# A change to a kernel

A Trainium2 kernel in Tile. Each change is traced through the code before it is run; then its result is given, and at the end why.

## The inputs

From the reference program:

~~~python
D_MODEL = 1024
BATCH = 1
SEQ = 128
DEPTH = 1
DEC_BATCH = 1
DEC_SEQ = 1024
PAST_LEN = 128
GRID_W = 64
MLA_HEADS = 8
Q_RANK = 384
KV_RANK = 256
NOPE_DIM = 64
ROPE_DIM = 32
MLA_V_DIM = 64
ROPE_BASE = 10000.0
Q_BLOCK = 128
MLA_SCALE = (NOPE_DIM + ROPE_DIM) ** -0.5
MLSTM_HEADS = 4
MLSTM_DK = 128
MLSTM_DV = 256
MLSTM_CHUNK = 64
FFN_HIDDEN = ((8 * D_MODEL // 3 + 255) // 256) * 256
EPS = 1e-6
IN_SIZES = (Q_RANK, KV_RANK, ROPE_DIM,
            MLSTM_HEADS * MLSTM_DK, MLSTM_HEADS * MLSTM_DK, MLSTM_HEADS * MLSTM_DV,
            4 * MLSTM_HEADS, MLSTM_HEADS * MLSTM_DV, 2 * D_MODEL)
N_IN = Q_RANK + KV_RANK + ROPE_DIM + 2 * MLSTM_HEADS * MLSTM_DK + 2 * MLSTM_HEADS * MLSTM_DV + 4 * MLSTM_HEADS + 2 * D_MODEL
kernel_name = "hybrid_mla_mlstm_diffusion_step"
~~~

The reference program's inputs, by name, type and shape:

~~~text
x_prompt: float32 [1, 128, 1024]
x_sample: float32 [1, 1024, 1024]
cache_ckv: float32 [1, 1, 128, 256]
cache_krope: float32 [1, 1, 128, 32]
state_C: float32 [1, 1, 2, 4, 256, 128]
state_n: float32 [1, 1, 2, 4, 128]
state_m: float32 [1, 1, 2, 4]
c: float32 [1, 1024]
c_ctx: float32 [1024]
w_mod: float32 [1, 1024, 6144]
b_mod: float32 [1, 6144]
g_norm_mix: float32 [1, 1024]
w_in: float32 [1, 1024, 5808]
b_gates: float32 [1, 16]
g_q_norm: float32 [1, 384]
w_uq: float32 [1, 384, 768]
g_kv_norm: float32 [1, 256]
w_ukv: float32 [1, 256, 1024]
g_mlstm_norm: float32 [1, 1024]
w_o_mla: float32 [1, 512, 1024]
w_o_mlstm: float32 [1, 1024, 1024]
w_out: float32 [1, 1024, 1024]
g_norm_ffn: float32 [1, 1024]
w_ffn_in: float32 [1, 1024, 5632]
w_ffn_out: float32 [1, 2816, 1024]
g_final: float32 [1024]
~~~

## The kernel

This version passes the check below. Parts that the changes do not touch are left out, as marked.

~~~python
import contextlib
import itertools
import numpy as np
import concourse.bass as bass
import concourse.tile as tile
from concourse import mybir
from concourse.masks import make_identity
F32 = mybir.dt.float32
R32 = mybir.dt.float32r
I32 = mybir.dt.int32
AF = mybir.ActivationFunctionType
ALU = mybir.AluOpType
# ... lines 13 to 15 left out
P = 128
D = 1024
KD = 8
TP = 128
TS = 1024
T = TP + TS
NCH = T // P
CW = 384
CHUNKS = [(i * CW, CW) for i in range(T // CW)]
HM = 4
DK = 128
DV = 256
VW = DV + 1
# ... lines 29 to 32 left out
ROPE = 32
AV = 64
QK = NOPE + ROPE
FFN = 2816
NF = FFN // P
HK = NF // 2
# ... lines 39 to 43 left out
GT = T // 2
HT = GT // 2
# ... lines 46 to 48 left out
class K:
# ... lines 50 to 53 left out
    def nm(self, s):
        self.n += 1
        return f"{s}_{self.n}"
    def hi(self, out, in_, scale=None):
        if scale is None:
            i = self.nc.scalar.activation(out, in_, AF.Copy)
        else:
            i = self.nc.scalar.activation(out, in_, AF.Copy, scale=scale)
        return i.ins
    def lo(self, out, in_, hi):
        return self.nc.vector.tensor_sub(out, in_, f32v(hi)).ins
    PB = {("ps1", "mm"): 6, ("ps1", "mx"): 2,
          ("ps2", "mm"): 2, ("ps2", "p1"): 4, ("ps2", "p3"): 2, ("ps3", "mx"): 3, ("ps3", "st"): 2, ("ps3", "pv"): 2, ("ps3", "mm"): 1, ("ps4", "mm"): 6, ("ps4", "m6"): 2}
    def bank(self, pool, tag):
        return pool.tile([P, 512], F32, name=self.nm(tag), tag=tag, bufs=self.PB[(pool.name, tag)])
    def load_w(self, src, kt, w, bufs=None):
        nc = self.nc
        n = kt * w
        raw = self.wp.tile([P, n], F32, name=self.nm("wr"), tag="wr", bufs=self.wb[0])
        nc.sync.dma_start(raw, src)
        h = self.wp.tile([P, n], R32, name=self.nm("wh"), tag="wo", bufs=self.wb[1])
        l = self.wp.tile([P, n], R32, name=self.nm("wl"), tag="wo", bufs=self.wb[1])
        self.hi(h, raw)
        self.lo(l, raw, h)
        return (h.rearrange("p (k f) -> p k f", k=kt), l.rearrange("p (k f) -> p k f", k=kt))
    def mm3(self, out, lhs, rhs, first, last):
        mm = self.nc.tensor.matmul
        mm(out, lhs[0], rhs[0], start=first, stop=False)
        mm(out, lhs[0], rhs[1], start=False, stop=False)
        self.pe = mm(out, lhs[1], rhs[0], start=False, stop=last).ins
    def gemm_tile(self, w, x, evac, pool, tag, chunks=CHUNKS, m=P, f0=0):
        kt = len(x)
        for ci, (c0, cw) in enumerate(chunks):
            ps = self.bank(pool, tag)
            for k in range(kt):
                self.mm3(ps[:m, :cw], (w[0][:, k, f0:f0 + m], w[1][:, k, f0:f0 + m]),
                         (x[k][0][:, c0:c0 + cw], x[k][1][:, c0:c0 + cw]), k == 0, k == kt - 1)
            evac(ps, c0, cw)
# ... lines 92 to 98 left out
        for _ in range(3):
# ... lines 100 to 103 left out
    def row_rstd(self, rbc, acc, n, pool, pp, tag, chunks=CHUNKS):
        nc = self.nc
        for c0, cw in chunks:
            nt = -(-cw // P)
            at = [min(i * P, cw - P) for i in range(nt)]
            st = self.bank(pp, tag)
            for i in range(nt):
                nc.tensor.matmul(st[:, i:i + 1], acc[:, c0 + at[i]:c0 + at[i] + P], self.ones[:, 0:1],
                                 start=True, stop=True)
            r = self.rsqrt(st[:, :nt], nt, n, pool)
            dg = pool.tile([P, nt, P], F32, name=self.nm("dg"), tag="rs_d")
            for i in range(nt):
                nc.vector.tensor_scalar(dg[:, i, :], self.ident, r[:, i:i + 1], None, op0=ALU.mult)
            bc = self.bank(pp, tag)
            for i in range(nt):
                s = slice(i * P - at[i], P)
                nc.tensor.matmul(bc[:, i * P:i * P + P - s.start], self.ones, dg[:, i, s], start=True, stop=True)
            nc.scalar.copy(rbc[:, c0:c0 + cw], bc[:, :cw])
    def sq_acc(self, acc, x, first, pool, w=T, tag="sq", bufs=None):
        nc = self.nc
        if first:
            nc.scalar.activation(acc, x, AF.Square)
        else:
            s = pool.tile([P, w], F32, name=self.nm("sq"), tag=tag, bufs=bufs)
            nc.scalar.activation(s, x, AF.Square)
            nc.vector.tensor_add(acc, acc, s)
    def modulate(self, raw, t, sc, sh, k):
        nc = self.nc
        nc.vector.tensor_scalar(raw[:, :TP], t[:, :TP], sc[:, k, 0:1], sh[:, k, 0:1], op0=ALU.mult, op1=ALU.add)
        nc.vector.tensor_scalar(raw[:, TP:], t[:, TP:], sc[:, k, 1:2], sh[:, k, 1:2], op0=ALU.mult, op1=ALU.add)
    def build(self):
        tc, nc, a, o = self.tc, self.nc, self.a, self.o
        with tc.tile_pool(name="const", bufs=1) as cp, \
# ... lines 137 to 144 left out
            self.mod2 = cp.tile([P, 4, 8, 2], F32, name="mod2")
            self.A1 = cp.tile([P, 8, 2], F32, name="A1")
            self.A2 = cp.tile([P, 8, 2], F32, name="A2")
# ... lines 148 to 156 left out
    def pool(self, name, **kw):
        return self.tc.tile_pool(name=name, bufs=1, reuse_waits="tile", **kw)
    def dram(self):
# ... lines 160 to 166 left out
        self.d_z = t([24, P, T], F32, name="d_z")
        self.d_hm = t([KD, P, T], F32, name="d_hm")
        self.d_qn = t([HA * NOPE, T], F32, name="d_qn")
        self.d_qr = t([HA * ROPE, T], F32, name="d_qr")
        self.d_ko = t([HA * NOPE, NK], F32, name="d_ko")
        self.d_vo = t([HA, P, NCH + 1, AV], F32, name="d_vo")
        self.d_kpe = t([ROPE, T], F32, name="d_kpe")
        self.d_att = [t([P, 2, T], F32, name=f"d_att{k}") for k in range(4)]
# ... lines 175 to 180 stand in the diff
        raws = []
        def load(i):
            src, kt, w = specs[i]
            raw = self.wp.tile([P, kt * w], F32, name=self.nm("wr"), tag="wr", bufs=self.wb[0])
            self.nc.sync.dma_start(raw, src)
            raws.append(raw)
        for i in range(min(ahead, len(specs))):
            load(i)
        if prime:
            yield
        for i, (_, kt, w) in enumerate(specs):
            if i + ahead < len(specs):
                load(i + ahead)
            h, l = (self.wp.tile([P, kt * w], R32, name=self.nm(n), tag="wo", bufs=self.wb[1]) for n in ("wh", "wl"))
            self.last = self.hi(h, raws[i]), self.lo(l, raws[i], h)
            yield (h.rearrange("p (k f) -> p k f", k=kt), l.rearrange("p (k f) -> p k f", k=kt))
    def push(self, gen):
        self.q.append(gen)
    def tick(self, n=1):
        while n and self.q:
            try:
                next(self.q[0])
                n -= 1
            except StopIteration:
                self.q.pop(0)
    def store(self, *args):
        self.stores.append(args)
    def flush(self, keep=0):
        while len(self.stores) > keep:
# ... lines 210 to 212 left out
    def rows(self, rbc, acc, n, pool, pp, tag):
        nc = self.nc
        W = acc.shape[-1]
# ... lines 216 to 235 left out
        return self.arB.tile(list(shape), dt, name=self.nm(name), tag=f"b{i}")
    def M(self, i, shape, name, dt=F32):
        return self.mp.tile(list(shape), dt, name=self.nm(name), tag=f"m{i}")
    def inputs(self):
        es = contextlib.ExitStack
        rb, ps, mm = es(), es(), es()
# ... lines 242 to 247 left out
        self.wp = self.w2.enter_context(self.pool("w"))
        self.wb = (4, 4)
        self.ub = 5
        pp = self.pp = ps.enter_context(self.tc.tile_pool(name="ps1", bufs=1, space=PSUM, reuse_waits="tile"))
# ... lines 252 to 255 left out
        self.sp = mm.enter_context(self.pool("u"))
# ... lines 257 to 276 left out
    def start(self, vp):
        nc, a, pp = self.nc, self.a, self.pp
        es = contextlib.ExitStack()
        sp = es.enter_context(self.pool("s1"))
# ... lines 281 to 283 left out
        XS = ((4, 2), (3, 12))
        X = [[self.slot(XS[i][j], [P, 4, GT], f"x{i}{j}", F32) for j in range(2)] for i in range(2)]
        xv = lambda k, j: X[k // 4][j][:, k % 4]
        def xload(j):
            for k in range(0, KD, 2):
                nc.sync.dma_start(X[k // 4][j][:, k % 4:k % 4 + 2],
                                  a["xT"][k:k + 2, :, j * GT:(j + 1) * GT].rearrange("k p t -> p k t"))
# ... lines 291 to 314 left out
            rw[f] = self.wp.tile([P, D], F32, name=self.nm("wr"), tag="wr", bufs=self.wb[0])
# ... lines 316 to 333 left out
        ar = self.slot(13, [P, 2, T], "ar", F32)
        acc, rbc = ar[:, 0], ar[:, 1]
        wv, vraw = {}, {}
        def vload(i):
            vraw[i] = self.wp.tile([P, 4 * DV], F32, name=self.nm("wr"), tag="wr", bufs=self.wb[0])
# ... lines 339 to 345 left out
            w = [self.wp.tile([P, 4 * DV], R32, name=self.nm(n), tag="wo", bufs=self.wb[1]) for n in ("wh", "wl")]
# ... lines 347 to 384 left out
        ps = {}
# ... lines 386 to 397 left out
        GA, GB = (0, 1, 2, 3, 5, 6), (7, 8, 4)
# ... lines 399 to 439 left out
                if k < KD - 1:
                    rload(f + 2 + i)
                row(f + i)
            rparams(k)
            for j, g in ((0, G0), (1, G1)):
                modk(k, j)
                vk(g, k)
        copy4(1)
# ... lines 448 to 453 stand in the diff
                    if h == 0 and grp is GA:
                        continue
                    for c in grp:
                        vmm(h, c, k)
                    if grp is GB and k in (3, 7) and h + 1 < HM:
                        loadv(h + 1, k // 4)
# ... lines 460 to 467 stand in the diff
        G = self.nc.gpsimd
        (b11, b12), (b21, b22) = X
        sub = lambda o, x, y: G.tensor_tensor(o, x, y, op=ALU.subtract)
        def split(name, src, i, j):
            h, l = self.slot(i, [P, 4, GT], "th"), self.slot(j, [P, 4, GT], "tl")
            self.hop[name] = (h, l)
            self.hi(h, src)
            yield
            self.lo(l, src, h)
            yield
        t1 = self.slot(7, [P, 4, GT], "t1", F32)
        sub(t1, b12, b11)
        yield
        yield
        yield from split("T1", t1, 4, 5)
        sub(b12, b22, b12)
        yield
        sub(b22, b22, t1)
        yield
        yield
        yield from split("T3", b12, 6, 7)
        t4 = xp.tile([P, 4, GT], F32, name="t4")
        sub(t4, b21, b22)
        yield
        yield
        yield from split("T2", b22, 2, 3)
        yield from split("T4", t4, 12, 13)
    def z_lat(self, x):
# ... lines 496 to 498 left out
        def lat_pair(names, ws, sq, acc):
            def dst(g):
                for nm, s in names:
                    if nm not in R:
                        R[nm] = self.M(s, [P, T], nm)
                return [R[nm][:, col(j, g)] for nm, _ in names for j in range(2)]
            def done(g):
# ... lines 506 to 513 left out
        acc = self.M(2, [P, T], "lacc")
# ... lines 515 to 518 left out
        acc = self.M(2, [P, T], "lacc")
# ... lines 520 to 531 left out
    def z_qk(self, h, x):
        nc, a, pp = self.nc, self.a, self.pp
        t = []
        def dst(g):
            if not t:
                t.extend(self.M(s, [P, T], n) for s, n in zip((0, 1) if h % 2 else (3, 5), ("qr", "kr")))
            return [t[i][:, j * GT + g * HT:j * GT + (g + 1) * HT] for i in range(2) for j in range(2)]
# ... lines 539 to 558 left out
    def z_big(self, p, x):
        nc = self.nc
        z = {}
        def dst(g):
            z[g] = self.M((0, 1)[g] if p % 2 else (3, 5)[g], [P, 2, 2, HT], "zo")
            return [z[g][:, i, j] for i in range(2) for j in range(2)]
        def done(g):
# ... lines 566 to 573 left out
    def background(self):
        nc, a = self.nc, self.a
        W = 512
        ms = self.bp.tile([P, 2, 32, 2], F32, name="ms")
        ws, old = {}, []
        def load(i):
            ws[i] = self.M(4 if i % 2 else 2, [P, 2, W], "wm")
            e, n = i // 16, 2 * (i % 16)
            nc.sync.dma_start(ws[i], a["wm2"][n:n + 2, :, e * W:(e + 1) * W].rearrange("n p k -> p n k"))
        def acc():
# ... lines 584 to 615 left out
        ka, kb, c0, c1 = (t[:, i] for i in range(4))
# ... lines 617 to 621 left out
        nc.gpsimd.tensor_tensor(ka, ka, c0, op=ALU.mult)
# ... lines 623 to 628 left out
    def gates(self):
        nc, a, o, pp = self.nc, self.a, self.o, self.pp
        V, S = nc.vector, nc.scalar
        M = self.M(4, [P, T], "g")
# ... lines 633 to 637 left out
        I, F, A, U, L, Z, N, E = (g() for _ in range(8))
        sel, sm, GB, SB = g(17), g(1, 8), g(2), g(18)
# ... lines 640 to 653 left out
        V.tensor_scalar(F, F, bf, None, op0=ALU.add)
        S.activation(A, F, AF.Abs)
        S.activation(A, A, AF.Exp, scale=-1.0)
        V.tensor_scalar(U, A, 1.0, None, op0=ALU.add)
# ... lines 658 to 663 left out
        V.scalar_tensor_tensor(F, F, 0.0, L, op0=ALU.min, op1=ALU.subtract)
        for r, st, _ in dirs:
            V.tensor_tensor_scan(A[r][:, ::st], self.ones[r], F[r][:, ::st], 0.0, op0=ALU.mult, op1=ALU.add)
        yield
        V.scalar_tensor_tensor(I, I, bi, A, op0=ALU.add, op1=ALU.subtract)
        for r, st, _ in dirs:
            V.tensor_tensor_scan(F[r][:, ::st], Z[r], I[r][:, ::st], NEG, op0=ALU.add, op1=ALU.max)
        nc.gpsimd.memset(GB, 0.0)
        for r, _, e in dirs:
# ... lines 673 to 678 left out
        ps = self.bank(pp, "mx")
        nc.tensor.matmul(ps[0:8, 0:18], sel[:, 9:17], SB, start=True, stop=True)
        V.tensor_copy(gb, ps[0:8, 0:18])
        G, bl = gb[:, 0:9], gb[:, 9:18]
# ... lines 683 to 690 left out
        ps = self.bank(pp, "mx")
        nc.tensor.matmul(ps[0:NR, 0:9], selT, mc, start=True, stop=True)
        V.scalar_tensor_tensor(SB[:, 0:9], ps[0:NR, 0:9], 1.0, sel[:, 0:9], op0=ALU.mult, op1=ALU.mult, accum_out=mr)
        V.tensor_scalar(L, F, mr, None, op0=ALU.max)
# ... lines 695 to 703 left out
        for r, _, e in dirs:
# ... lines 705 to 719 left out
        raw = []
# ... lines 721 to 725 left out
        ld = []
# ... lines 727 to 741 left out
        t, self.half = self.half[:, 1], None
# ... lines 743 to 747 left out
        self.half, self.sn = None, 0
# ... lines 749 to 751 left out
        ws = self.wstream(specs)
        w = next(ws)
        cc, cch, ccl = (self.sp.tile([P, 2, P], dt, name=n, tag="u2", bufs=self.ub)
                        for n, dt in (("cc", F32), ("cch", R32), ("ccl", R32)))
# ... lines 756 to 807 left out
            def evac(ps, c0, cw):
                nc.scalar.activation(t[:, c0:c0 + cw], ps[:, :cw], AF.Copy, scale=SCALE)
# ... lines 810 to 843 left out
    def z2(self, mm):
# ... lines 845 to 850 left out
        with self.pool("ml", side="right") as mp, self.tc.tile_pool(name="ps2", bufs=1, space=PSUM, reuse_waits="tile") as pp:
# ... lines 852 to 863 left out
                def load(i=i):
                    if i >= 0 and steps[i][3]:
                        sg[i] = []
                        for g in range(2):
                            c = steps[i][1]
                            sg[i].append(mp.tile([P, 4, P], F32, name=self.nm("sg"), tag="sg", bufs=4))
                            nc.sync.dma_start(sg[i][g], self.d_z[4 * g:4 * g + 4, :, c * P:(c + 1) * P].rearrange("f p t -> p f t"))
                    if i + 3 < n:
                        ld[i + 3] = self.mload(i + 3, *steps[i + 3], mp)
                    self.flush(2)
# ... lines 874 to 901 left out
    def mload(self, i, d, c, carried, second, mp):
# ... lines 903 to 913 left out
        if carried:
            Q = mp.tile([P, HM, P], F32, name=self.nm("Q"), tag="Q", bufs=3)
            eng.dma_start(Q, self.d_q[c])
            W = self.wp.tile([P, HM, P], F32, name=self.nm("W"), tag="ws", bufs=3)
# ... lines 918 to 921 left out
        G = nc.gpsimd
        r = 64 * d + c
        h4 = lambda t: t.rearrange("p (h t) -> p h t", h=HM)
        last = c == (NCH - 1 if d == 0 else 1)
# ... lines 926 to 945 left out
        V = self.Vt[c]
# ... lines 947 to 949 left out
        mm = nc.tensor.matmul
# ... lines 951 to 1014 left out
        G = self.nc.sync
# ... lines 1016 to 1049 left out
    def attention(self):
        tc, nc, a = self.tc, self.nc, self.a
        self.e3 = contextlib.ExitStack()
        pp = self.e3.enter_context(tc.tile_pool(name="ps3", bufs=1, space=PSUM, reuse_waits="tile"))
        with tc.tile_pool(name="at", bufs=1, reuse_waits="tile") as ap:
# ... lines 1055 to 1082 left out
            for i, (h, b) in enumerate(units):
# ... lines 1084 to 1088 left out
                U = self.unit(h, b)
# ... lines 1090 to 1135 left out
        g, c0 = c // 2, c % 2 * HT
# ... lines 1137 to 1145 left out
        self.yt = self.e2.enter_context(self.pool("yt", side="right"))
# ... lines 1147 to 1153 left out
        raw = []
# ... lines 1155 to 1170 left out
    def o_mlstm(self):
        nc = self.nc
        ws = self.wstream([(self.a["w_om"][f], KD, P) for f in range(KD)], 2, prime=True)
        next(ws)
        yield
        for f in range(KD):
            w = next(ws)
            for c0, cw in CHUNKS:
                ps = self.bank(self.pp, "mm")
                z = self.ap.tile([P, CW], F32, name=self.nm("t2"), tag="t2", bufs=2)
# ... lines 1181 to 1189 left out
    def maxima(self, h, b):
        nc, pp = self.nc, self.pp
        q, k, _ = self.sets[h % 2]
# ... lines 1193 to 1218 left out
    def scores(self, U, c):
        nc, ap = self.nc, self.ap
        q, k, _ = self.sets[U["h"] % 2]
# ... lines 1222 to 1237 left out
        G = nc.gpsimd
# ... lines 1239 to 1266 left out
    def output(self, U):
# ... lines 1268 to 1276 left out
        rh = ap.tile([P, 2], R32, name=self.nm("rh"), tag="rh", bufs=2)
        rl = ap.tile([P, 2], F32, name=self.nm("rl"), tag="rl", bufs=2)
        nc.vector.tensor_copy(rh[:, :nt], rd[:, :nt])
        self.lo(rl[:, :nt], rd[:, :nt], rh[:, :nt])
        for t in range(nt):
            for e, x in enumerate((f32v(rh), rl)):
# ... lines 1283 to 1287 left out
        t2 = ap.tile([AV, 256], F32, name=self.nm("av"), tag="av", bufs=2)
        nc.scalar.copy(t2[:, :n], pv[AV:, :n])
        nc.vector.tensor_add(t2[:, :n], t2[:, :n], pv[0:AV, :n])
        nc.vector.tensor_mul(t2[:, :n], t2[:, :n], pv[0:AV, 256:256 + n])
        at = ap.tile([AV, 2, 256], R32, name=self.nm("ao"), tag="ao", bufs=2)
        self.hi(at[:, 0, :n], t2[:, :n])
        self.lo(at[:, 1, :n], t2[:, :n], at[:, 0, :n])
        r = AV * (h % 2)
        nc.sync.dma_start(self.d_att[h // 2][r:r + AV, :, U["q0"]:U["q0"] + n], f32v(at[:, :, :n]))
    def take(self, shape, name, dt=R32, pool=None):
        i = next(i for i, s in enumerate(self.slots) if pool is None or s[0].name == pool)
        s = self.slots.pop(i)
        t = s[0].tile(list(shape), dt, name=self.nm(name), tag=s[1])
        self.slot_of[id(t)] = s, t
        return t, s
    def free(self, s):
        self.slots.append(s)
    def merge(self):
# ... lines 1306 to 1315 stand in the diff
                q.dma_start(sa, self.d_z[8 + f])
                t2 = ap.tile([P, T], F32, name=self.nm("t2"), tag=f"t2{f % 2}")
                q.dma_start(t2, self.d_t2[f])
                return sa, t2
            W, FL, ps = self.W, {}, self.ps
            FL[0] = fload(0, nc.scalar)
            for g in (1, 0):
                self.aload(3, g, ap.tile([P, 2, GT], R32, name=f"att3{g}"))
            FL[1] = fload(1)
            for f in range(KD):
                if f > 1:
# ... lines 1327 to 1416 stand in the diff
            if lo < hi:
                c = slice(lo - c0, hi - c0)
# ... lines 1419 to 1426 stand in the diff
        s = lambda: wp.tile([P, 4, P], F32, name=self.nm("ws"), tag="ws", bufs=3)
        def split(src):
            t = wp.tile([P, 2, 4, P], R32, name=self.nm("wo"), tag="wo", bufs=self.wb[1])
            self.ea = self.hi(t[:, 0], src)
            self.lo(t[:, 1], src, t[:, 0])
            return t
# ... lines 1433 to 1450 stand in the diff
            t = self.wp.tile([P, KD, P], F32, name=self.nm("wr"), tag="wr", bufs=self.wb[0])
            self.ld = nc.sync.dma_start(t, a.rearrange("p (k f) -> p k f", k=KD)).ins
            r.append(t)
# ... lines 1454 to 1483 stand in the diff
                    done(g)
# ... lines 1485 to 1528 stand in the diff
        G = nc.gpsimd
        B = {}
        def room(n):
            while len(self.slots) < n + self.reserve:
                yield
        def load(i, j):
            yield from room(3)
            B[i, j] = []
            for k0, n in self.KS:
                t, s = self.take([P, n, HT], "gr", F32)
                c = g * GT + j * HT
                nc.sync.dma_start(t, self.d_g[i * HK + k0:i * HK + k0 + n, :, c:c + HT].rearrange("k p t -> p k t"))
                B[i, j].append((t, s))
        def split(name, x, last=False):
            o = []
            for (t, s), (k0, n) in zip(x, self.KS):
                yield from room(2)
                (h, s0), (l, s1) = self.take([P, n, HT], "xh"), self.take([P, n, HT], "xl")
                self.hi(h, t)
                self.lo(l, t, h)
                o.append((h, l, s0, s1))
                if last:
                    self.free(s)
                yield
            self.out[g, name] = o
        def sub(o, x, y, free=None):
            for (a, _), (b, _), (c, _) in zip(o, x, y):
                G.tensor_tensor(a, b, c, op=ALU.subtract)
                if free:
                    self.free(free.pop(0)[1])
                yield
# ... lines 1560 to 1564 left out
        t1 = [self.take([P, n, HT], "t1", F32) for k0, n in self.KS]
# ... lines 1566 to 1577 left out
    OUT = (("A11", "B11"), ("S1", "T1"), ("S2", "T2"), ("S3", "T3"), ("A12", "B21"), ("S4", "B22"), ("A22", "T4"))
    def out_w(self):
        nc, a = self.nc, self.a
        steps = [(w, p) for _ in range(2) for w, _ in self.OUT for p in range(KD // 2)]
        raws = []
        def load(i):
            w, p = steps[i]
            if w[0] == "A":
                src = a["w_fo"][2 * p + int(w[1]) - 1][:, (int(w[2]) - 1) * HK * P:int(w[2]) * HK * P]
            else:
                src = self.d_w[p, int(w[1]) - 1]
            r = []
            for k0, n in ((0, 8), (8, 3)):
                t = self.wp.tile([P, n * P], F32, name=self.nm("wr"), tag="wr", bufs=self.wb[0])
                nc.sync.dma_start(t, src[:, k0 * P:(k0 + n) * P])
                r.append(t)
            raws.append(r)
# ... lines 1595 to 1602 left out
                t = self.wp.tile([P, 2, n * P], R32, name=self.nm("wo"), tag="wo", bufs=self.wb[1])
# ... lines 1604 to 1607 left out
    def ffn_out(self):
        nc, sp, pp = self.nc, self.sp, self.pp
        add = nc.vector.tensor_add
        ws = self.out_w()
        for g in range(2):
            acc = sp.tile([P, GT], F32, name=self.nm("acc"), tag="uu", bufs=3)
            D = {}
# ... lines 1615 to 1624 left out
            def done(p, e, j):
                f, c = 2 * p + e, g * GT + j * HT
                x1 = sp.tile([P, HT], F32, name=self.nm("x1"), tag="sa", bufs=2)
# ... lines 1628 to 1631 left out
            for i, (_, nm) in enumerate(self.OUT):
# ... lines 1633 to 1637 left out
                X = self.out.pop((g, nm))
                if i == 0:
                    D = {p: self.take([P, 4, HT], "d", F32) for p in range(KD // 2)}
                self.reserve = KD // 2 if g == 0 and i > 4 else 0
                for p in range(KD // 2):
# ... lines 1643 to 1645 left out
                    for (h, l, _, _), (k0, n) in zip(X, self.KS):
                        for q in range(n):
                            self.mm3(b, w[k], (h[:, q], l[:, q]), k == 0, k == HK - 1)
                            k += 1
                    d = [D[p][0][:, q] for q in range(4)]
                    if i < 2:
                        nc.scalar.copy(d[i], b)
                    elif i == 2:
                        add(d[2], d[0], b)
                        add(d[1], d[1], d[2])
                    elif i == 3:
                        add(d[2], d[2], b)
                        add(d[3], d[1], b)
                        done(p, 1, 1)
                    elif i == 4:
                        add(d[0], d[0], b)
                        done(p, 0, 0)
                    elif i == 5:
                        add(d[1], d[1], b)
                        done(p, 0, 1)
                    else:
                        add(d[2], d[2], b)
                        done(p, 1, 0)
                    for _ in range(2):
                        if not (g == 0 and i < 5 and (1, "B11") in self.out):
                            next(self.builds, None)
                for h, l, s0, s1 in X:
                    self.free(s0)
                    self.free(s1)
                if i == 5:
                    final(1)
# ... lines 1677 to 1697 stand in the diff
def build(tc, a, o):
    K(tc, a, o).build()
def _blocks(w, cols):
    k = w.shape[0] // P
    return [np.ascontiguousarray(w[:, c].reshape(k, P, -1).transpose(1, 0, 2)).reshape(P, -1) for c in cols]
def layout(inp):
    g = {k: np.asarray(v) for k, v in inp.items()}
    f = np.float32
    d = {}
    x = np.concatenate([g["x_prompt"][0], g["x_sample"][0]], 0)
    d["xT"] = x.T.reshape(KD, P, T)
    d["cT"] = np.stack([g["c_ctx"], g["c"][0]], 1).reshape(KD, P, 2).transpose(1, 0, 2)
    wm = g["w_mod"][0]
    d["wm1"] = np.stack([np.concatenate([wm[:, c:c + 256], wm[:, D + c:D + c + 256]], 1).reshape(2, 4, P, 512)
                         .transpose(0, 2, 1, 3).reshape(2, P, 2048) for c in range(0, 768, 256)])
    d["wm3"] = np.stack([wm[:, c:c + P].T for k in range(6, KD) for c in (k * P, D + k * P)])
    d["wm2"] = wm[:, 2048:].T.reshape(32, P, D)
# ... lines 1715 to 1735 left out
    sp = np.zeros((D, P), f)
# ... lines 1737 to 1740 left out
    tiles = lambda m, n=P: np.stack(_blocks(m, [slice(i, i + n) for i in range(0, m.shape[1], n)]))
# ... lines 1742 to 1763 left out
    d["w_fo"] = tiles(g["w_ffn_out"][0])
# ... lines 1765 to 1769 left out
    half = ROPE // 2
# ... lines 1771 to 1799 left out
~~~

## The check

Each version is built for the chip and then run in the instruction-level simulator with its race detector on. The run must end, and the outputs must be finite and agree with the reference within bounds. A version can fail by a data race, a semaphore race, a deadlock, NaN or inf, wrong values, a read of memory that it has not written, or a refusal by the build. The simulator fills memory that was never written with NaN and refuses most reads of bytes that still belong to an earlier tile. Tile gives a tile its slot at its first write; tiles of one tag take their slots in the order in which the code first writes them, while other ready work may be reordered; a deadlock over slots is found when the kernel is built. The race detector takes semaphore waits and drains, with what follows from them, as order. Queue order serves between TensorE's matmuls and transposes, except in the row-tile case below; on another engine it does not order a compute instruction's write after an earlier compute instruction's read, whatever the distance. It also counts as data races, when nothing orders them, two engines on one PSUM bank and 32-partition quadrant, reads included; two matmuls from different row tiles of one tiling mode into one bank and quadrant; and two Pool instructions in which different Q7 cores both read or both write the same 16 partitions, the cores being counted from each operand's start partition. A wait on an engine's compute instruction covers its earlier compute instructions. Most reads of SBUF or PSUM bytes last written under another tensor's name are refused, padding included.

## Change 1, to the kernel above

~~~diff
--- before.py
+++ after.py
@@ -175,6 +175,7 @@
         self.d_t2 = t([KD, P, T], F32, name="d_t2")
         self.d_x1 = t([KD, P, T], F32, name="d_x1")
         self.d_w = t([KD // 2, 4, P, HK * P], F32, name="d_w")
+        self.d_wo = t([KD // 2, 4, P, 4 * P], F32, name="d_wo")
         self.d_g = t([NF, P, T], F32, name="d_g")
     V_GMIX, V_GFFN, V_GFIN, V_GML, V_GQ, V_GKV, V_BG = 0, 8, 16, 24, 32, 35, 37
     def wstream(self, specs, ahead=2, prime=False):
@@ -448,6 +449,8 @@
         es.close()
         xp = es.enter_context(self.pool("x"))
         self.push(self.t_ops(X, xp))
+        pre = self.prep(lambda p, f: a["w_o"][p + 4 * f], 4, self.d_wo,
+                        [xp.tile([P, 1024], F32, name=n) for n in ("pr", "ps")])
         for h in range(HM):
             for grp in (GA, GB):
                 for k in range(KD):
@@ -460,8 +463,13 @@
                     if h and grp is GA:
                         with self.tc.issue_after(self.last[0]), self.tc.issue_after(self.last[1]):
                             self.tick()
+                    elif grp is GB:
+                        with self.tc.issue_after(self.last[0]), self.tc.issue_after(self.last[1]):
+                            next(pre, None)
                 for c in grp:
                     vout(h, c)
+        for _ in pre:
+            pass
         self.drain()
         es.close()
     def t_ops(self, X, xp):
@@ -1306,10 +1314,12 @@
         tc, nc, a = self.tc, self.nc, self.a
         pool = lambda n, **kw: tc.tile_pool(name=n, bufs=1, reuse_waits="tile", **kw)
         self.es = es = contextlib.ExitStack()
-        self.ub = 4
+        self.ub = 5
         yp = es.enter_context(pool("y", side="right"))
-        self.slots = [(yp, f"y{i}") for i in range(16)]
-        y = [[self.take([P, 2, GT], "y") for _ in range(KD)] for g in range(2)]
+        self.slots = [(yp, f"y{i}") for i in range(24)]
+        y = [[[self.take([P, 4, HT], "y", F32) for _ in range(2)] for _ in range(2)] for _ in range(2)]
+        self.out = {}
+        self.builds = self.both(*(self.y_ops(g, y[g]) for g in (1, 0)))
         with pool("ma") as ap:
             def fload(f, q=nc.sync):
                 sa = ap.tile([P, T], F32, name=self.nm("sa"), tag=f"sa{f % 2}")
@@ -1327,90 +1337,207 @@
                     W.append(self.load_w(a["w_oa"][f], 4, P))
                     FL[f] = fload(f)
                 sa, t2 = FL[f]
-                def evac(p, c0, cw):
-                    c = slice(c0, c0 + cw)
-                    yt = y[c0 // GT][f][0]
-                    yc = slice(c0 % GT, c0 % GT + cw)
-                    nc.vector.tensor_mul(sa[:, c], sa[:, c], p[:, :cw])
-                    nc.vector.tensor_add(t2[:, c], t2[:, c], sa[:, c])
-                    self.hi(yt[:, 0, yc], t2[:, c])
-                    self.lo(yt[:, 1, yc], t2[:, c], yt[:, 0, yc])
                 for c in (2, 3, 0, 1):
                     self.products(f, c, (3,) if f < 2 else range(4))
-                    evac(ps.pop((f, c)), c * HT, HT)
+                    t = slice(c * HT, c * HT + HT)
+                    nc.vector.tensor_mul(sa[:, t], sa[:, t], ps.pop((f, c))[:, :HT])
+                    nc.vector.tensor_add(y[c // 2][f // 4][c % 2][0][:, f % 4], t2[:, t], sa[:, t])
+                    if f > 3:
+                        next(self.builds)
+            while (0, "T1") not in self.out:
+                next(self.builds)
         self.e3.close()
         pp = self.pp = es.enter_context(tc.tile_pool(name="ps4", bufs=1, space=PSUM, reuse_waits="tile"))
         self.w2.close()
         self.wp = es.enter_context(pool("w2"))
         self.wb = (4, 6)
-        ar = es.enter_context(pool("ar"))
         self.sp = es.enter_context(pool("st"))
-        self.slots += [(ar, f"a{i}") for i in range(7)] + [(self.yt, f"t{i}") for i in range(6)]
+        self.slots += [(self.yt, f"t{i}") for i in range(6)]
         for k in range(KD):
             nc.vector.tensor_scalar(self.A2[:, k, :], self.mod2[:, 2, k, :], 1.0,
                                     self.vec[:, self.V_GFFN + k:self.V_GFFN + k + 1], op0=ALU.add, op1=ALU.mult)
-        raw = self.w_out(0, y[0])
-        h2 = self.h2_ops(0, *raw)
-        raw = self.w_out(1, y[1])
-        self.h2 = [h2, self.h2_ops(1, *raw)]
-    def w_out(self, g, y):
-        nc, a, sp = self.nc, self.a, self.sp
-        blk = [[self.take([P, 4, HT], "x1", F32) for _ in range(2)] for _ in range(2)]
-        acc = sp.tile([P, GT], F32, name=self.nm("acc"), tag="uu", bufs=3)
-        ops = [(y[k][0][:, 0], y[k][0][:, 1]) for k in range(KD)]
-        for f in range(KD):
-            w = self.load_w(a["w_o"][f], KD, P)
-            xo = sp.tile([P, GT], F32, name=self.nm("xo"), tag="sa", bufs=2)
-            nc.sync.dma_start(xo, a["xT"][f][:, g * GT:(g + 1) * GT])
-            def evac(p, c0, cw):
-                b = blk[f // 4][c0 // HT][0]
-                self.residual(b[:, f % 4], p, xo[:, c0:c0 + cw], self.mod2[:, 0, f], g * GT + c0, cw)
-                self.sq_acc(acc[:, c0:c0 + cw], b[:, f % 4], f == 0, sp, cw, "u2", self.ub)
-                nc.sync.dma_start(self.d_x1[f, :, g * GT + c0:g * GT + c0 + cw], b[:, f % 4])
-            self.gemm_tile(w, ops, evac, self.pp, "mm", chunks=[(0, HT), (HT, HT)])
-        for k in range(KD):
-            self.free(y[k][1])
-        return blk, acc
-    def h2_ops(self, g, blk, acc):
+        self.w_out()
+    def both(self, *gens):
+        gens = list(gens)
+        while gens:
+            for g in list(gens):
+                if next(g, gens) is gens:
+                    gens.remove(g)
+                yield
+    def room(self, n):
+        while len(self.slots) < n:
+            yield
+    def operand(self, key, t, s=None):
+        yield from self.room(2)
+        (h, s0), (l, s1) = self.take([P, 4, HT], "xh"), self.take([P, 4, HT], "xl")
+        self.hi(h, t)
+        yield
+        self.lo(l, t, h)
+        self.out[key] = (h, l, (s0, s1))
+        if s:
+            self.free(s)
+        yield
+    def y_ops(self, g, B):
+        sub = lambda o, x, y: self.nc.gpsimd.tensor_tensor(o, x, y, op=ALU.subtract)
+        ((b11, s11), (b12, s12)), ((b21, s21), (b22, s22)) = B
+        yield from self.operand((g, "B11"), b11)
+        yield from self.room(1)
+        t1, st1 = self.take([P, 4, HT], "t1", F32)
+        sub(t1, b12, b11)
+        self.free(s11)
+        yield
+        yield from self.operand((g, "T1"), t1)
+        sub(t1, b22, t1)
+        sub(b12, b22, b12)
+        yield
+        yield from self.operand((g, "T2"), t1)
+        yield from self.operand((g, "T3"), b12, s12)
+        sub(t1, b21, t1)
+        yield from self.operand((g, "B21"), b21, s21)
+        yield from self.operand((g, "B22"), b22, s22)
+        yield from self.operand((g, "T4"), t1, st1)
+    def operand_of(self, g, nm):
+        n = 0
+        while (g, nm) not in self.out:
+            next(self.builds)
+            n += 1
+            assert n < 100, (g, nm, len(self.slots))
+        return self.out[g, nm]
+    def wo_w(self):
+        nc, a = self.nc, self.a
+        steps = [(w, p) for w, _ in self.OUT for p in range(0, KD // 2, 2)]
+        raws = []
+        def load(i):
+            w, p = steps[i]
+            if w[0] == "A":
+                f, c = p + 4 * (int(w[1]) - 1), 512 * (int(w[2]) - 1)
+                src = a["w_o"][f:f + 2, :, c:c + 512]
+            else:
+                src = self.d_wo[p:p + 2, int(w[1]) - 1]
+            t = self.wp.tile([P, 2, 512], F32, name=self.nm("wr"), tag="wr", bufs=self.wb[0])
+            nc.sync.dma_start(t, src.rearrange("q p c -> p q c"))
+            raws.append(t)
+        load(0)
+        load(1)
+        for i in range(len(steps)):
+            if i + 2 < len(steps):
+                load(i + 2)
+            r = raws.pop(0)
+            for q in range(2):
+                t = self.wp.tile([P, 2, 4, P], R32, name=self.nm("wo"), tag="wo", bufs=self.wb[1])
+                x = r[:, q].rearrange("p (k f) -> p k f", k=4)
+                self.hi(t[:, 0], x)
+                self.lo(t[:, 1], x, t[:, 0])
+                yield t
+    def w_out(self):
+        nc, a, sp, pp = self.nc, self.a, self.sp, self.pp
+        add, G = nc.vector.tensor_add, nc.gpsimd
+        ws = self.wo_w()
+        acc = [sp.tile([P, GT], F32, name=self.nm("acc"), tag="uu", bufs=3) for _ in range(2)]
+        blk = [{} for _ in range(2)]
+        self.h2 = [{}, {}]
+        self.ready2 = set()
+        X = {}
+        def xload(i):
+            e, j = {3: (1, 1), 4: (0, 0), 5: (0, 1), 6: (1, 0)}[i]
+            for g in range(2):
+                X[i, g] = self.take([P, 4, HT], "xt", F32)
+                c = g * GT + j * HT
+                nc.sync.dma_start(X[i, g][0], a["xT"][4 * e:4 * e + 4, :, c:c + HT].rearrange("f p t -> p f t"))
+        def step(i, g, p, b):
+            D = blk[g]
+            d = [D[q][0][:, p] if q in D else None for q in range(4)]
+            if i < 2:
+                nc.scalar.copy(d[i], b)
+            elif i == 2:
+                add(d[2], d[0], b)
+                G.tensor_tensor(d[1], d[1], d[2], op=ALU.add)
+            else:
+                q = {3: 3, 4: 0, 5: 1, 6: 2}[i]
+                add(d[q], d[1] if i == 3 else d[q], b)
+                if i == 3:
+                    add(d[2], d[2], b)
+                e, j = q // 2, q % 2
+                f, c = p + 4 * e, g * GT + j * HT
+                self.residual(d[q], d[q], X[i, g][0][:, p], self.mod2[:, 0, f], c, HT)
+                r = acc[g][:, j * HT:(j + 1) * HT]
+                if i in (3, 4) and p == 0:
+                    nc.scalar.activation(r, d[q], AF.Square)
+                else:
+                    s = sp.tile([P, HT], F32, name=self.nm("sq"), tag="u2", bufs=self.ub)
+                    nc.scalar.activation(s, d[q], AF.Square)
+                    G.tensor_tensor(r, r, s, op=ALU.add)
+                nc.sync.dma_start(self.d_x1[f, :, c:c + HT], d[q])
+        def half(g, j):
+            self.row_rstd(acc[g][:, j * HT:(j + 1) * HT], acc[g][:, j * HT:(j + 1) * HT], D, sp, pp, "m6", chunks=[(0, HT)])
+            self.ready2.add((g, j))
+        for i, (_, nm) in enumerate(self.OUT):
+            ops = [self.operand_of(g, nm) for g in range(2)]
+            if i < 4:
+                for g in range(2):
+                    blk[g][i] = self.take([P, 4, HT], "x1", F32)
+            if 2 <= i < 6:
+                xload(i + 1)
+            w = {}
+            for g, p in [(g, p) for p in range(4) for g in range(2)] if i < 6 else [(g, p) for g in range(2) for p in range(4)]:
+                if p not in w:
+                    w[p] = next(ws)
+                b = self.bank(pp, "mm")[:, :HT]
+                h, l, _ = ops[g]
+                for k in range(4):
+                    self.mm3(b, (w[p][:, 0, k], w[p][:, 1, k]), (h[:, k], l[:, k]), k == 0, k == 3)
+                step(i, g, p, b)
+                next(self.builds, None)
+                if i == 6 and p == 3:
+                    half(g, 0)
+            for g in range(2):
+                for s in ops[g][2]:
+                    self.free(s)
+                if i > 2:
+                    self.free(X.pop((i, g))[1])
+            if i == 5:
+                for g in range(2):
+                    half(g, 1)
+                self.builds = itertools.chain(self.builds, self.both(*(self.h2_ops(g, blk[g], acc[g]) for g in range(2))))
+    def h2_ops(self, g, D, acc):
         nc = self.nc
-        V, G = nc.vector, nc.gpsimd
-        self.row_rstd(acc, acc, D, self.sp, self.pp, "m6", chunks=[(0, HT), (HT, HT)])
-        B = [[blk[i][j] for j in range(2)] for i in range(2)]
-        for j in range(2):
-            for k in range(KD):
-                x = B[k // 4][j][0][:, k % 4]
+        sub = lambda o, x, y: nc.gpsimd.tensor_tensor(o, x, y, op=ALU.subtract)
+        def modulate(e, j):
+            while (g, j) not in self.ready2:
+                yield
+            for p in range(4):
+                k = 4 * e + p
+                x = D[2 * e + j][0][:, p]
                 r = acc[:, j * HT:(j + 1) * HT]
                 t0 = g * GT + j * HT
                 for lo, hi, s in ((t0, min(t0 + HT, TP), 0), (max(t0, TP), t0 + HT, 1)):
                     if lo < hi:
                         c = slice(lo - t0, hi - t0)
-                        V.scalar_tensor_tensor(x[:, c], x[:, c], self.A2[:, k, s:s + 1], r[:, c], op0=ALU.mult, op1=ALU.mult)
+                        nc.vector.scalar_tensor_tensor(x[:, c], x[:, c], self.A2[:, k, s:s + 1], r[:, c], op0=ALU.mult, op1=ALU.mult)
                         nc.scalar.activation(x[:, c], x[:, c], AF.Identity, bias=self.mod2[:, 1, k, s:s + 1])
-        op = {}
-        def split(name, src):
-            (h, s0), (l, s1) = self.take([P, 4, HT], "th"), self.take([P, 4, HT], "tl")
-            self.hi(h, src)
-            self.lo(l, src, h)
-            op[name] = (h, l, (s0, s1))
-        (b11, s11), (b12, s12), (b21, s21), (b22, s22) = B[0] + B[1]
+                if p % 2:
+                    yield
+        ((b12, s12), (b11, s11)), ((b22, s22), (b21, s21)) = (D[0], D[1]), (D[2], D[3])
+        yield from modulate(0, 1)
+        yield from self.operand((g, "h11"), b11)
+        yield from modulate(1, 1)
+        yield from self.operand((g, "h21"), b21)
+        yield from modulate(0, 0)
+        yield from self.room(1)
         t1, st1 = self.take([P, 4, HT], "t1", F32)
-        split("B11", b11)
-        G.tensor_tensor(t1, b12, b11, op=ALU.subtract)
+        sub(t1, b12, b11)
         self.free(s11)
-        split("T1", t1)
-        G.tensor_tensor(b12, b22, b12, op=ALU.subtract)
-        G.tensor_tensor(t1, b22, t1, op=ALU.subtract)
-        split("T2", t1)
-        split("T3", b12)
-        self.free(s12)
-        split("B22", b22)
-        self.free(s22)
-        G.tensor_tensor(t1, b21, t1, op=ALU.subtract)
-        split("T4", t1)
-        self.free(st1)
-        split("B21", b21)
+        yield
+        yield from self.operand((g, "t1"), t1)
+        yield from modulate(1, 0)
+        sub(t1, b22, t1)
+        sub(b12, b22, b12)
+        yield from self.operand((g, "t2"), t1)
+        yield from self.operand((g, "t3"), b12, s12)
+        sub(t1, b21, t1)
         self.free(s21)
-        return op
+        yield from self.operand((g, "h22"), b22, s22)
+        yield from self.operand((g, "t4"), t1, st1)
     def residual(self, out, p, x, g, c0, cw):
         nc = self.nc
         for lo, hi, j in ((c0, min(c0 + cw, TP), 0), (max(c0, TP), c0 + cw, 1)):
@@ -1419,8 +1546,8 @@
                 nc.vector.scalar_tensor_tensor(out[:, c], p[:, c], g[:, j:j + 1], x[:, c],
                                                op0=ALU.mult, op1=ALU.add)
     ORDER = (("A11", "B11"), ("S2", "T2"), ("S1", "T1"), ("S3", "T3"), ("A12", "B21"), ("S4", "B22"), ("A22", "T4"))
-    NA = 3
-    def w_ops(self, ra, ru):
+    EARLY = (("A11", "B11"), ("A12", "B21"), ("S1", "T1"), ("S2", "T2"), ("S3", "T3"), ("S4", "B22"), ("A22", "T4"))
+    def w_ops(self, ra, ru, order):
         nc, wp = self.nc, self.wp
         G = nc.gpsimd
         a11, a12, a21, a22 = ra[:, 0:4], ra[:, 4:8], ru[:, 0:4], ru[:, 4:8]
@@ -1433,18 +1560,13 @@
         s1, s2 = s(), s()
         G.tensor_tensor(s1, a21, a22, op=ALU.add)
         G.tensor_tensor(s2, s1, a11, op=ALU.subtract)
-        yield split(a11)
-        yield split(s2)
-        yield split(s1)
-        s3 = s()
-        G.tensor_tensor(s3, a11, a21, op=ALU.subtract)
-        yield split(s3)
-        yield split(a12)
-        s4 = s()
-        G.tensor_tensor(s4, a12, s2, op=ALU.subtract)
-        yield split(s4)
-        yield split(a22)
-    def pair(self, src, x, groups, dst, done, free=None, mid=None, tick=0):
+        src = {"A11": a11, "A12": a12, "A22": a22, "S1": s1, "S2": s2}
+        for w, _ in order:
+            if w in ("S3", "S4"):
+                src[w] = s()
+                G.tensor_tensor(src[w], *((a11, a21) if w == "S3" else (a12, s2)), op=ALU.subtract)
+            yield split(src[w])
+    def pair(self, src, x, groups, dst, done, free=None, tick=0, order=ORDER):
         nc, sp = self.nc, self.sp
         r = []
         for a in src:
@@ -1454,30 +1576,35 @@
         m1, u2, d = {}, {}, {}
         def add(*args):
             self.ev = nc.vector.tensor_add(*args).ins
-        for i, w in enumerate(self.w_ops(*r)):
-            nm = self.ORDER[i][1]
-            if i == 2 and mid:
-                mid()
+        for i, w in enumerate(self.w_ops(*r, order)):
+            nm = order[i][1]
             for g in groups:
                 h, l = x(nm, g)
                 b = self.bank(self.pp, "mm")[:, :HT]
                 for k in range(4):
                     self.mm3(b, (w[:, 0, k], w[:, 1, k]), (h[:, k], l[:, k]), k == 0, k == 3)
-                if i == 0:
+                if nm == "B11":
                     m1[g] = sp.tile([P, HT], F32, name=self.nm("m1"), tag="u2", bufs=self.ub)
                     nc.scalar.copy(m1[g], b)
-                elif i == 1:
+                    continue
+                if g not in d and nm != "T2":
+                    d[g] = dst(g)
+                if nm == "T2":
                     u2[g] = sp.tile([P, HT], F32, name=self.nm("u2"), tag="u2", bufs=self.ub)
                     add(u2[g], m1[g], b)
-                elif i == 2:
-                    d[g] = dst(g)
-                    add(d[g][1], u2[g], b)
-                elif i == 3:
+                    if order is self.EARLY:
+                        nc.gpsimd.tensor_tensor(d[g][1], d[g][1], u2[g], op=ALU.add)
+                elif nm == "T1":
+                    if order is self.EARLY:
+                        nc.scalar.copy(d[g][1], b)
+                    else:
+                        add(d[g][1], u2[g], b)
+                elif nm == "T3":
                     add(d[g][2], u2[g], b)
                     add(d[g][3], d[g][1], b)
-                elif i == 4:
+                elif nm == "B21":
                     add(d[g][0], m1[g], b)
-                elif i == 5:
+                elif nm == "B22":
                     add(d[g][1], d[g][1], b)
                 else:
                     add(d[g][2], d[g][2], b)
@@ -1485,44 +1612,56 @@
             if free:
                 free(nm)
             self.tick(tick)
-    def ffn_in(self, p, groups, last):
+    H2 = {"B11": "h11", "B21": "h21", "B22": "h22", "T1": "t1", "T2": "t2", "T3": "t3", "T4": "t4"}
+    def ffn_in(self, p):
         nc, sp = self.nc, self.sp
         t = {}
+        last = p == NF - 1
         def dst(g):
             t[g] = [sp.tile([P, GT], F32, name=self.nm(n), tag=n, bufs=m) for n, m in (("sa", 2), ("uu", 3))]
-            return [y[:, j * HT:(j + 1) * HT] for y in t[g] for j in range(2)]
+            return [y[:, j * HT:(j + 1) * HT] for y in t[g] for j in (1, 0)]
         def done(g):
             sa, uu = t[g]
             nc.scalar.activation(sa, sa, AF.Silu)
             nc.gpsimd.tensor_tensor(uu, uu, sa, op=ALU.mult)
             nc.sync.dma_start(self.d_g[p, :, g * GT:(g + 1) * GT], uu)
+        def x(nm, g):
+            if p:
+                return self.h2[g][nm]
+            self.h2[g][nm] = self.operand_of(g, self.H2[nm])
+            next(self.builds, None)
+            return self.h2[g][nm][:2]
         def free(nm):
-            for g in groups:
+            for g in range(2):
                 for s in self.h2[g][nm][2]:
                     self.free(s)
-        self.pair([self.a["w_ff"][2 * p + i] for i in range(2)], lambda nm, g: self.h2[g][nm][:2], groups, dst, done,
-                  free=free if last else None, tick=2 if last else 1)
-    def prep(self):
-        nc, sp = self.nc, self.sp
+        self.pair([self.a["w_ff"][2 * p + i] for i in range(2)], lambda nm, g: x(nm, g)[:2], (0, 1), dst, done,
+                  free=free if last else None, tick=2 if last else 1, order=self.ORDER if p else self.EARLY)
+    def prep(self, src, n, dst, tiles=None):
+        nc = self.nc
         G = nc.gpsimd
+        slots = []
+        if tiles is None:
+            tiles, slots = zip(*(self.take([P, 1024], "pr", F32) for _ in range(2)))
+        tr, ts = (t.rearrange("p (a c) -> p a c", a=4) for t in tiles)
         for p in range(KD // 2):
-            for c0 in range(0, HK * P, 256):
-                n = min(256, HK * P - c0)
-                r = sp.tile([P, 2, 2, 256], F32, name=self.nm("pr"), tag="pr")
-                with self.tc.issue_after(self.ld):
+            for c0 in range(0, n * P, 256):
+                m = min(256, n * P - c0)
+                with self.tc.issue_after(self.ld) if slots else contextlib.nullcontext():
                     for f in range(2):
-                        nc.sync.dma_start(r[:, f, :, :n], self.a["w_fo"][2 * p + f].rearrange("p (h c) -> p h c", h=2)[:, :, c0:c0 + n])
+                        nc.sync.dma_start(tr[:, 2 * f:2 * f + 2, :m], src(p, f).rearrange("p (h c) -> p h c", h=2)[:, :, c0:c0 + m])
                 yield
-                s = sp.tile([P, 4, 256], F32, name=self.nm("ps"), tag="ps")
-                a11, a12, a21, a22 = (r[:, f, h, :n] for f in range(2) for h in range(2))
-                s1, s2, s3, s4 = (s[:, i, :n] for i in range(4))
+                a11, a12, a21, a22 = (tr[:, i, :m] for i in range(4))
+                s1, s2, s3, s4 = (ts[:, i, :m] for i in range(4))
                 G.tensor_tensor(s1, a21, a22, op=ALU.add)
                 G.tensor_tensor(s2, s1, a11, op=ALU.subtract)
                 yield
                 G.tensor_tensor(s3, a11, a21, op=ALU.subtract)
                 G.tensor_tensor(s4, a12, s2, op=ALU.subtract)
-                nc.sync.dma_start(self.d_w[p][:, :, c0:c0 + n].rearrange("s p c -> p s c"), s[:, :, :n])
+                nc.sync.dma_start(dst[p][:, :, c0:c0 + m].rearrange("s p c -> p s c"), ts[:, :, :m])
                 yield
+        for s in slots:
+            self.free(s)
     KS = ((0, 4), (4, 4), (8, 3))
     def out_ops(self, g):
         nc = self.nc
@@ -1677,21 +1816,20 @@
             final(0)
             for p in range(KD // 2):
                 self.free(D[p][1])
+    PREP = 2
     def ffn(self):
-        nc, a, sp, pp = self.nc, self.a, self.sp, self.pp
+        a = self.a
         self.q = []
-        todo = [(p, (0,)) for p in range(self.NA)] + [(p, (1,)) for p in range(self.NA)] + \
-            [(p, (0, 1)) for p in range(self.NA, NF)]
-        for i, (p, g) in enumerate(todo):
-            if i == 6:
-                self.push(self.prep())
-            if i == len(todo) - 1:
+        for p in range(NF):
+            if p == self.PREP:
+                self.push(self.prep(lambda p, f: a["w_fo"][2 * p + f], HK, self.d_w))
+            if p == NF - 1:
                 self.drain()
                 self.out = {}
                 self.reserve = KD // 2
                 self.builds = itertools.chain(self.out_ops(0), self.out_ops(1))
                 self.push(self.builds)
-            self.ffn_in(p, g, i == len(todo) - 1)
+            self.ffn_in(p)
         self.ffn_out()
         self.es.close()
         self.e2.close()
~~~

### Trace

1. The diff, in order.
 - `dram`: adds `self.d_wo`, [4, 4, P, 512].
 - v loop: adds the generator `pre`, two [P, 1024] tiles "pr" and "ps" in pool "x", and one `next(pre, None)` per GB trip.
 - `merge`: `self.ub` 4 to 5, 16 y slots to 24, y becomes F32 blocks [P, 4, HT], and `self.builds` is stepped inside the f loop.
 - Pool "ar" is gone, and `t{i}` slots join after "w2" opens.
 - New `both`, `room`, `operand`, `y_ops`, `operand_of`, `wo_w`; `w_out` becomes a seven-product scheme.
 - `h2_ops` becomes a generator; `w_ops` and `pair` take an order, with `EARLY` for p = 0.
 - `prep` is generalised and `ffn` loops p once over both groups.

2. `d_wo`. The lambda gives `a["w_o"][p + 4 * f]`, [P, 1024]. Viewed as h=2, each half is 512 columns. With n = 4, c0 runs 0, 256, so `m` = 256 and `tr[:, 2f:2f+2, :256]` fits [P, 4, 256]. Per p and c0 there are three yields, 24 in all. `for _ in pre: pass` ends it before `es.close()`, so all 4x4 planes are stored before `wo_w` reads `self.d_wo[p:p + 2, ...]`. The Pool subtractions use SBUF tiles on all 128 partitions, so each core keeps to its own 16. This closes.

3. Space. A y slot is 4*288*4 = 4608 bytes. After "w2" opens: +8 slots (36864), minus ar's 7 (32256), plus one u2 (1152), minus the old "pr" and "ps" (8192). The net is a decrease. In `merge`, the eight extra slots stand beside "ma" and pool "w"; the left-out lines hold several of the sizes, so that total cannot be formed.

4. Blocks in `merge`. `y[g][e][j]`, with e = f // 4 and j = c % 2, is written by `tensor_add(y[c // 2][f // 4][c % 2][0][:, f % 4], ...)`. So plane q of `y[1][1][1]` is written only at f = 4 + q, c = 3. For f = 0..3 the e = 0 blocks fill. At f = 4 both e = 0 blocks of each g are whole, so a build that reads b11 and b12 is well founded from then on.

5. When does each build step read? `self.both(*(self.y_ops(g, y[g]) for g in (1, 0)))` alternates, g = 1 first, yielding after every inner step. So total tick 2m-1 is g = 1's step m, and tick 2m is g = 0's step m. `if f > 3: next(self.builds)` stands inside `for c in (2, 3, 0, 1)`, giving four ticks per f, 16 in all.

6. The steps of `y_ops`:
 - step 1: `operand` B11, `self.hi`, yield.
 - step 2: `self.lo`, yield.
 - step 3: take t1, `sub(t1, b12, b11)`, free s11, yield.
 - step 4: T1 hi.
 - step 5: T1 lo, and `self.out[(g, "T1")]` is set.
 - step 6: `sub(t1, b22, t1)` and `sub(b12, b22, b12)`, yield.
 
 Does `room` stall it long enough for b22 to fill? There are 24 slots and 8 are taken, so 16 are free. B11 for both g takes 4 (12 left), t1 takes 2 and s11 gives 2 back (12), T1 takes 4 (8). `len(self.slots) < n` is never true, and no stall yield is added.

7. Place step 6 of g = 1 at total tick 11. Ticks 1 to 4 are f = 4, 5 to 8 are f = 5, 9 to 12 are f = 6. Tick 11 follows the third c of f = 6, c = 0. There b22 is `B[1][1]` = `y[1][1][1]`, which has planes 0, 1 and 2 from f = 4, 5, 6 at c = 3. Plane 3 is written at f = 7, c = 3, later in program order.

8. Does `sub` touch plane 3? `b22` is passed whole, [P, 4, HT], with no slice. `G.tensor_tensor(t1, b22, t1)` therefore reads 288 columns of plane 3 that no instruction has yet written under this tile. Tile orders by program order, so the later f = 7 write is made to wait for this read rather than the reverse. Scheduling cannot mend it.

9. The same for g = 0: its step 6 is tick 12, after f = 6, c = 1. `y[0][1][1]` has planes 0 to 2 (f = 6, c = 1 has just been written); plane 3 is again missing. Both groups fail alike. `while (0, "T1") not in self.out` changes nothing, since (0, "T1") is set at tick 10.

10. Could the slot hold valid bytes? The 24 slots lie in a newly opened pool, and each y block is the first tile in its tag. Any bytes there are either never written or left by a tile of an earlier pool under another name. Either kind is refused or is NaN fill.

11. Remaining places, slots in `w_out`. After 16 ticks, each group holds three raw blocks, t1, and B11, T1, T2 at two each: 20 of 24, and six `t` slots join, so 10 are free. At i = 0, two blk slots leave 8; four steps per group run T3 and B21, ending at 4; freeing B11 gives 8. At i = 1: 6, then B22 (2, then 4), then T4 (0, then 2); freeing T1 gives 6. At i = 2, blk and `xload(3)` leave 2, and T2 restores 4, giving 6. At i = 3: 2, then T3 and X give 8. `take` finds a slot at each of these points.

12. `pair` with `EARLY`: B11 makes m1. B21 calls `dst` and sets d[0]. T1 copies into d[1]. T2 makes u2 and Pool adds it into d[1]. T3 uses u2 and d[1]. All reads follow writes, and the Pool add names only SBUF. In `w_ops`, the fourth "ws" tile (S4) takes s1's slot, whose split is already emitted before S3. This closes.

13. `step` in `w_out`: `scalar.copy(d[i], b)` and Vector's `add` read PSUM with a single PSUM input each; Pool gets only `d` and `acc`. The Trainium skill's PSUM page says GpSimd has no PSUM access and that a Vector instruction may take at most one PSUM tensor input. Both limits are kept.

14. Weighing. Step 8's read is fixed by program order and met on every schedule, in `merge`, before `w_out` and the feed-forward part run. Later plane 3 of t1 and b12 would also carry wrong data into T2, T3 and T4, but the read itself is met first. NaN is the neighbouring outcome, should the bytes be virgin and only their value be caught. The forecast is a refused read of bytes not yet written for that tile.

Verdict before the run: it reads memory that it has not written, or goes out of bounds (chance of passing: 4 in 100).

### Result

The version read memory that it had not written, or went out of bounds.

~~~text
RuntimeError: Attempt to read data for sbuf tensor y_2985_15103 (id: 1968) accessed memory that's potentially conflicting with
  - hm1_9364 (line 1172, 
~~~

## Trying a fix

Steps 7 to 9 found it: `y_2985_15103` fits b22, whose unwritten plane 3 likely lies over `hm1_9364` (line 1172 is its line; the message is cut there). A repair must hold both groups' sixth steps until f = 7 is written; stopping once (0, "T1") exists does so.

~~~diff
--- before.py
+++ after.py
@@ -1343,5 +1343,5 @@
                     nc.vector.tensor_mul(sa[:, t], sa[:, t], ps.pop((f, c))[:, :HT])
                     nc.vector.tensor_add(y[c // 2][f // 4][c % 2][0][:, f % 4], t2[:, t], sa[:, t])
-                    if f > 3:
+                    if f > 3 and (0, "T1") not in self.out:
                         next(self.builds)
             while (0, "T1") not in self.out:
~~~

Tick 10 sets (0, "T1") and ends stepping in `merge`, so both subtractions on b22 follow every y write. `w_out` then starts with 14 free slots; its eight ticks per product leave 8, 6, 6 and 8 free after the first four products, and each T operand is ready in time. The low point is 0, after T4's takes, with no take then due. Left are space totals on left-out lines and races in code not reached before. Chance of passing: 76 in 100.

The patched version passed the check.

The run confirms that stopping at tick 10 removes the refused read and leaves no further failure in the check; the patched version was not run on a chip. The patch cures the order fault. It gives up the six later ticks in `merge`, so the work of steps 6 to 8 of each group moves into `w_out`. The `while` loop that follows has nothing left to do. By the code, a gate before `sub(t1, b22, t1)` in `y_ops` that yields until the last plane of that group's b22 is written would also serve (not run).

## Why change 1 failed

The rule that decides the case is stated in the check: most reads of SBUF or PSUM bytes last written under another tensor's name are refused. Before the change, `w_out` received the `y` tiles only after the loop over `f` had ended, so every plane was written before `w_out` read it.

By the code, a chip would be harmed too: leftover bytes enter plane 3 of T2, T3 and T4, and nothing recomputes them (not run).

The trace in hindsight. The forecast was right, and by the real cause. Steps 5 to 8 decided it.

One step is false. Step 13 says "Pool gets only `d` and `acc`"; Pool also reads the square `s` in `G.tensor_tensor(r, r, s, op=ALU.add)`. That tile comes from `sp` in SBUF, so the PSUM finding stands.

The result settles what step 10 left open: the bytes belonged to an earlier tile and were not virgin. The patched version shows the remaining new code sound in the simulator. Step 11's slot counts assume 16 early ticks, and the patched version makes 10. Step 3 formed no total for `merge`, since several sizes stand on left-out lines; the space fits, since the patched version was built.

To carry over. When a generator is advanced from inside the loop that fills its inputs, number its steps against the loop trips and check that every plane of a block read whole has been written before that step.
